# A change to a kernel

A Trainium2 kernel in raw Bass. Each change is traced through the code before it is run; then its result is given, and at the end why.

## The inputs

From the reference program:

~~~python
D_MODEL = 1024
BATCH = 1
SEQ = 512
DEPTH = 2
EPS = 1e-6
GM_WIDTH = 512
GM_GROUPS = 4
GM_GROUP_DIM = GM_WIDTH // GM_GROUPS
GM_CHUNK = 128
SSM_INNER = 1024
SSM_HEAD_DIM = 64
SSM_HEADS = SSM_INNER // SSM_HEAD_DIM
SSM_GROUPS = 2
SSM_STATE = 128
SSM_CONV = 4
SSM_CONV_DIM = SSM_INNER + 2 * SSM_GROUPS * SSM_STATE
SSM_CHUNK = 128
DA_HEADS = 4
DA_HEAD_DIM = 64
DA_V_DIM = 2 * DA_HEAD_DIM
DA_QK_WIDTH = DA_HEADS * 2 * DA_HEAD_DIM
DA_WIDTH = DA_HEADS * DA_V_DIM
ROPE_DIM = DA_HEAD_DIM // 4
ROPE_THETA = 500000.0
Q_BLOCK = 128
N_BRANCH = 3
IN_SIZES = (GM_WIDTH, GM_WIDTH, SSM_INNER, SSM_CONV_DIM, SSM_HEADS, DA_QK_WIDTH, DA_QK_WIDTH, DA_WIDTH, N_BRANCH * D_MODEL)
IN_DIM = sum(IN_SIZES)
FFN_DIM = 2816
FFN_CONV = 3
GROUP_WIDTH = D_MODEL // 2
D_MIX = 3 * GROUP_WIDTH
BLOCK = 128
RMS_EPS = 1e-6
NEG_INF = -1e30
MLA_HEADS = 8
MLA_NOPE_DIM = 64
MLA_ROPE_DIM = 32
MLA_QK_DIM = MLA_NOPE_DIM + MLA_ROPE_DIM
MLA_V_DIM = 64
MLA_Q_LORA = 256
MLA_KV_LORA = 128
def setup_inputs(seed=0):
    out = dict(first_inputs(seed))
    for name, value in second_inputs(seed + 1).items():
        if name != "x":
            out[name + "_2"] = value
    return out
def setup_inputs(seed=0):
    import zlib
    import numpy as np
    out = dict(_drawn_inputs(seed))
    spreads = {}
    factors = {'gm_v_norm_g': 3.641,
     'ssm_conv_b': 2.909,
     'da_lambda': 5.764,
     'ffn_conv_b': 2.833,
     'norm_g_2': 4.779,
     'mla_q_a_norm_2': 25.238,
     'mla_kv_a_norm_2': 27.442,
     'mla_q_norm_2': 24.798,
     'mla_k_norm_2': 25.443,
     'swa_q_norm_2': 39.779,
     'swa_k_norm_2': 39.856,
     'swa_sinks_2': 62.272}
    for name, (base, spread) in spreads.items():
        noise = np.random.default_rng([zlib.crc32(name.encode()), seed]).standard_normal(out[name].shape)
        drawn = base * np.exp(spread * noise) if base else spread * noise
        out[name] = jnp.asarray(drawn.astype(out[name].dtype))
    for name, factor in factors.items():
        out[name] = (out[name] * factor).astype(out[name].dtype)
    return out
~~~

## The kernel

This version passes the check below. Parts that the changes do not touch are left out, as marked.

~~~python
from contextlib import ExitStack
import numpy as np
import concourse.bass as bass
from concourse import mybir
F32 = mybir.dt.float32
F32R = mybir.dt.float32r
ALU = mybir.AluOpType
ACT = mybir.ActivationFunctionType
AX = mybir.AxisListType
P = 128
SEQ = 512
D = 1024
DEPTH = 2
TT = SEQ // P
KD = D // P
EPS = 1e-6
NEG = -1e30
GM_W, GM_G = 512, 4
SSM_I, SSM_H, SSM_P, SSM_N, SSM_G, SSM_K = 1024, 16, 64, 128, 2, 4
SSM_C = SSM_I + 2 * SSM_G * SSM_N
DA_H, DA_D = 4, 64
# ... lines 22 to 28 left out
MLA_H, MLA_NOPE, MLA_ROPE, MLA_V, Q_LORA, KV_LORA = 8, 64, 32, 64, 256, 128
MLA_QK = MLA_NOPE + MLA_ROPE
SWA_H, SWA_KV, SWA_D = 8, 2, 64
GROUP = 512
LAT = Q_LORA + KV_LORA + MLA_ROPE
B_GMLA = LAT
B_CONV = B_GMLA + GROUP
B_SWA = B_CONV + 4 * GROUP
SWA_COLS = (SWA_H + 2 * SWA_KV) * SWA_D
B_GSWA = B_SWA + SWA_COLS
# ... lines 39 to 41 left out
BANKS = 4
# ... lines 43 to 49 left out
        self.at, self.total = {}, 0
    def take(self, name, n):
        self.at[name] = self.total
        self.total += n
# ... lines 54 to 59 left out
def wait(eng, sem, value):
    if isinstance(value, int) and value <= 0:
        return
    eng.wait_ge(sem, value)
# ... lines 64 to 76 left out
    alibi = np.where((dist >= 0) & (dist < P), -slopes[:, None, None] * dist.astype(f)[None], NEG).astype(f)
# ... lines 78 to 83 left out
def program(nc, t, out, depth=DEPTH, depth2=DEPTH):
    with ExitStack() as ctx:
# ... lines 86 to 92 left out
        def S(name):
            if name not in sems:
                sems[name] = ctx.enter_context(nc.semaphore(name))
            return sems[name]
# ... lines 97 to 117 left out
        eps = sb("eps", [P, 1])
# ... lines 119 to 131 left out
        def cut(n, shape=None, **kw):
# ... lines 133 to 135 left out
        def at(off, n, shape=None, **kw):
            a = arena[:, off:off + n]
            return a.rearrange(shape, **kw) if shape else a
        def parts_at(name, off, n):
            return over(name, arena_at + 4 * off, [P, n, SEQ], F32R)
        pg = ctx.enter_context(nc.psum_tensor("pg", [P, BANKS, SEQ], F32))
# ... lines 142 to 237 left out
        for name, slabs, units in [("dt", 1, 1), ("xbc", 12, 12), ("nb1", 12, 12), ("gu", 4, 4), ("gate_a", 8, 8), ("a", 8, 8), ("qkv", 12, 12),
                                   ("gate_b", 8, 8), ("b", 8, 8), ("gate_c", 8, 8), ("c", 8, 8), ("out", 8, 8), ("up", 44, 44), ("down", 24, 8)]:
# ... lines 240 to 293 left out
        lat = at(0, TT * LAT, "p (t c) -> p t c", t=TT)
        alibi = at(0, 2048, "p (h k) -> p h k", h=SWA_H)
        swn = at(2048, TT * SWA_COLS, "p (t c) -> p t c", t=TT)
        y2 = at(5120, 4096, "p (i s) -> p i s", i=8)
        yconv = at(9216, 2048, "p (i s) -> p i s", i=4)
        lat_val = at(11264, 1536, "p (i s) -> p i s", i=3)
        lat_lo = parts_at("lat_lo", 11264, 3)
        lat_hi = parts_at("lat_hi", 12800, 3)
        qh = at(14336, 3072, "p (t h d) -> p t h d", t=TT, d=MLA_QK)
# ... lines 303 to 308 stand in the diff
        pt = at(11264, 2 * PT_AT[TT], "p (b n) -> p b n", b=2)
        e2 = [sq[:, 0, :], sq[:, 1, :], rms[:, :]]
        kd = [conv_in[:, 3, 4 + 256 * i:260 + 256 * i] for i in range(2)] + [at(26624 + 256 * i, 256) for i in range(2)]
        cv_h, cv_row = conv_in[:, 1, 4:4 + SEQ], conv_in[:, 2, 4:4 + SEQ]
        swa_sq = [at(0, 2048, "p (t h d) -> p t h d", t=TT, d=SWA_D), at(26624, 512, "p (t h d) -> p t h d", t=TT, d=SWA_D)]
        SWA_HEADS = [slice(0, SWA_H), slice(SWA_H, SWA_H + SWA_KV)]
        qts = at(14336, 2048, "p (j s) -> p j s", j=4)
        kts = at(16384, 1024, "p (j s) -> p j s", j=2)
        pts = at(17408, 2048, "p (b n) -> p b n", b=2)
        lg = at(23552, 2048, "p (b n) -> p b n", b=2)
        y2_val = [y2[:, i, :] for i in range(4)] + [yconv[:, i, :] for i in range(4)] + [y2[:, 4 + i, :] for i in range(4)]
# ... lines 320 to 330 stand in the diff
        PM2.take("lat_t", 3)
        STEPS2 = MLA_H * TT
        FILLS = STEPS2 // 2
        PV_AT = [5, 9, 13]
        for g in range(FILLS):
# ... lines 336 to 341 left out
            PM2.take(("score", 2 * g), 1)
            PM2.take(("score", 2 * g + 1), 1)
            if g >= 1:
                PM2.take(("w_t", 2 * g - 2), 1)
# ... lines 346 to 356 stand in the diff
                PM2.take(("s_w_t", h - 1), 2)
        PM2.take(("s_pv", SWA_H // 2 - 1), 1)
        PM2.take("sums_next", 1)
# ... lines 360 to 370 stand in the diff
        def slab_words2(s):
            if s < v_swa:
                return 2 * LAT
            if v_swa + 4 <= s < v_g1:
# ... lines 375 to 383 left out
        hi_done, split_done, slab_done, rows_done = S("hi_done"), S("split_done"), S("slab_done"), S("rows_done")
        bank_free = [S(f"bank_free{i}") for i in range(BANKS)]
        pm_ready = S("pm_ready")
# ... lines 387 to 389 left out
        def first_load(sp, s, before, dst, src):
            wait(sp, slab_done, before - (before - 1 - s) % RAW)
            sp.dma_start(dst, src).then_inc(first_landed[s], 16)
        def load(sp, s, m, it, dst, src):
            wait(sp, slab_done, count(s - RAW + 1, m, it))
            sp.dma_start(dst, src).then_inc(landed[s % RAW], 16)
# ... lines 396 to 401 left out
        def split_hi(act, s, m, it, n=SLAB):
            if s >= RAW:
                wait(act, landed[s % RAW], count(16 * (s // RAW), 4 * m, it))
            wait(act, slab_done, count(s - HI + 1, m, it))
# ... lines 406 to 408 left out
        def split_lo(dve, s, m, it, n=SLAB):
            wait(dve, hi_done, count(s + 1, m, it))
# ... lines 411 to 416 left out
        def take_bank(pe, u, m, it):
            wait(pe, bank_free[u % BANKS], count(u // BANKS, m // BANKS, it))
            return pg[:, u % BANKS, :]
        def slab_t(pe, s, u, m, it, a_hi, a_lo, kk, first=True, last=True, mu=None, ready=None):
            wait(pe, split_done, count(s + 1, m, it))
            bank = take_bank(pe, u, m if mu is None else mu, it) if first else pg[:, u % BANKS, :]
            hi = w_hi[:, s % HI, 0:kk * P].rearrange("p (k n) -> p k n", k=kk)
            lo = low_view(s, kk, P)
            for k in range(kk):
                if ready is not None:
                    ready(k)
                done = mm3(bank, hi[:, k, :], lo[:, k, :], a_hi(k), a_lo(k), first and k == 0, last and k == kk - 1)
            done.then_inc(slab_done, 1)
        def slab_n(pe, s, u, a_hi, a_lo, n, slabs, kk, j, ready=None):
# ... lines 431 to 436 left out
            for tt in range(TT):
                if j == 0:
                    take_bank(pe, u + tt, 0, 0)
                for k in range(kk):
                    kt = kk * j + k
                    done = mm3(pg[:, (u + tt) % BANKS, 0:n], a_hi(kt)[:, tt * P:(tt + 1) * P],
# ... lines 443 to 447 left out
        def slabs_n(pe, s, u, a_hi, a_lo, n, slabs, kk, ready=None):
# ... lines 449 to 458 left out
        def take_pm(pe, i):
            wait(pe, pm_free[i % 4], i // 4)
            return pmb(i)
# ... lines 462 to 466 left out
        def transposes(pe, use, parts):
            bank = take_pm(pe, use)
            for dst, src in parts(bank):
                done = nc.tensor.transpose(dst, src, ident[0:src.shape[0], 0:src.shape[0]])
# ... lines 471 to 488 left out
        def norm_sums_pe(pe, j, use):
            bank = take_pm(pe, use)
            pe.wait_ge(S("sq_added"), (KD - 1) * (j + 1))
            for tt in range(TT):
                done = nc.tensor.matmul(bank[:, tt:tt + 1], sq_sum[:, tt * P:(tt + 1) * P], ones[:, 0:1], start=True, stop=True)
# ... lines 494 to 497 left out
        def norm_spread_pe(pe, use):
            bank = take_pm(pe, use)
            for tt in range(TT):
                done = nc.tensor.matmul(bank[:, tt * P:(tt + 1) * P], norm_inv[:, tt:tt + 1].broadcast_to([P, P]), ident, start=True, stop=True)
# ... lines 502 to 534 left out
        def unit_left(eng, u, m=0, it=0):
            wait(eng, bank_free[u % BANKS], count(u // BANKS + 1, m // BANKS, it))
        def unit_filled(eng, s, u, m=0, it=0):
            wait(eng, slab_done, count(s + 1, m, it))
            return pg[:, u % BANKS, :]
# ... lines 540 to 564 left out
        def _(act):
# ... lines 566 to 582 left out
            with act.Fori(0, depth) as l:
# ... lines 584 to 649 left out
                def gates(dst, s, u, first, n, func):
                    for i in range(first, first + n):
                        nc.scalar.activation(dst[:, i, :], unit_filled(act, s + i, u + i), func).then_inc(bank_free[(u + i) % BANKS], 1)
# ... lines 653 to 699 left out
                for n in range(FILLS1):
# ... lines 701 to 722 left out
                    if LAG <= n < STEPS + LAG:
# ... lines 724 to 728 left out
                        for kt in range(qi + 1):
                            done = nc.scalar.activation(wt(h, kt)[:, (qi - kt) * P:(qi - kt + 1) * P], bank[:, kt * P:(kt + 1) * P], ACT.Copy)
                        done.then_inc(pm_free[u % 4], 1)
                    if n < STEPS:
# ... lines 733 to 735 left out
                        for m in range(2):
                            u, o = PM[("score", n)] + m, 8 * n + 2 * m
                            act.wait_ge(S("neg_max"), 2 * n + m + 1)
                            nc.scalar.activation(ee[n % 3][:, m, 0:(qi + 1) * P], pmb(u)[:, 0:(qi + 1) * P], ACT.Exp,
                                                 bias=sst[:, o + 1:o + 2], scale=DA_D ** -0.5,
# ... lines 741 to 747 left out
                chain(nc.scalar.activation(sub_sum[:, 0:DA_H - 1, :].rearrange("p h t -> p (h t)"), sub_sum[:, 0:DA_H - 1, :].rearrange("p h t -> p (h t)"), ACT.Sqrt,
                                           bias=eps[:, :], scale=1.0 / P))
# ... lines 750 to 770 left out
                def up(it):
                    for v in range(2):
                        for b in range(2):
# ... lines 774 to 778 left out
                            nc.scalar.activation(facc[:, j, :], conv_in[:, j, 4:4 + SEQ], ACT.Identity, bias=fconv_b[:, bass.ds(i, 1)],
                                                 scale=fconv_w[:, i, 2:3]).then_inc(S("f_tap"), 1)
# ... lines 781 to 792 left out
            with act.Fori(0, depth2) as l:
# ... lines 794 to 803 left out
                for tt in range(TT):
                    bank = rows_filled(act, v_lat + 3, n_lat, tt, 0)
                    nc.scalar.activation(lat[:, tt, :], bank[:, 0:LAT], ACT.Copy).then_inc(bank_free[(n_lat + tt) % BANKS], 1)
# ... lines 807 to 814 left out
                nc.scalar.activation(small2[:, 12:16], small2[:, 4:8], ACT.Sqrt, bias=eps[:, :], scale=1.0 / KV_LORA).then_inc(S("lat_rms"), 1)
                def swa_in(a, c0, n):
                    for tt in range(TT):
                        u = n_swa + 4 * a + tt
                        bank = rows_filled(act, v_swa + 4 * a + 3, n_swa + 4 * a, tt, 1 + a)
                        nc.scalar.activation(swn[:, tt, c0:c0 + n], bank[:, 0:n], ACT.Copy).then_inc(bank_free[u % BANKS], 1)
# ... lines 821 to 824 left out
                for i in range(3):
                    u = PM2["lat_t"] + i
                    g = g_qa[:, i:i + 1] if i < 2 else g_kva
                    nc.scalar.activation(lat_val[:, i, :], pm_filled(act, u), ACT.Identity, scale=g).then_inc(pm_free[u % 4], 1)
# ... lines 829 to 832 left out
                def gates(first, n):
                    for i in range(first, first + n):
                        dst = yconv[:, i, :] if i < 4 else y2[:, i - 4, :]
                        nc.scalar.activation(dst, unit_filled(act, gate_slab(i), gate_unit(i)), ACT.Silu).then_inc(bank_free[gate_unit(i) % BANKS], 1)
                        hi_ahead2(gate_slab(i))
                gates(0, GATES_FIRST)
                u = n_hd
                for j, (kk, n) in enumerate(HEADS_KN):
                    for tt in range(TT):
                        bank = rows_filled(act, v_hd + j, n_hd + TT * j, tt, 3 + j)
                        if j < 2:
                            nc.scalar.activation(qh[:, tt].rearrange("p h d -> p (h d)")[:, 512 * j:512 * j + n], bank[:, 0:n], ACT.Copy)\
                                .then_inc(bank_free[u % BANKS], 1)
                        else:
                            parts = bank.rearrange("p (h d) -> p h d", d=MLA_NOPE + MLA_V)
                            hs = slice(4 * (j - 2), 4 * (j - 2) + 4)
                            nc.scalar.activation(kh[:, tt, hs, 0:MLA_NOPE], parts[:, :, 0:MLA_NOPE], ACT.Copy)
# ... lines 850 to 870 stand in the diff
                        nc.scalar.activation(qkt[0:MLA_QK, h % 2, i, :], pm_filled(act, u)[0:MLA_QK, :], ACT.Identity, scale=g_cols[0:MLA_QK, i:i + 1])\
                            .then_inc(pm_free[u % 4], 1)
                def exponentials(n):
                    u, w, o = PM2[("score", n)], (n % TT + 1) * P, 128 + 4 * n
                    if n >= 3:
                        act.wait_ge(pm_ready, PM2[("w_t", n - 3)] + 1)
                    act.wait_ge(S("neg_max"), n + 1)
                    nc.scalar.activation(e2[n % 3][:, 0:w], pmb(u)[:, 0:w], ACT.Exp, bias=st2[:, o + 1:o + 2], scale=MLA_QK ** -0.5,
                                         accum_out=st2[:, o + 2:o + 3]).then_inc(pm_free[u % 4], 1)
                def weights_in(n):
                    h, qi, u = n // TT, n % TT, PM2[("w_t", n)]
                    if h >= 2:
                        act.wait_ge(pm_ready, PM2[("pv", h // 2 - 1)] + 1)
                    bank = pm_filled(act, u)
                    for kt in range(qi + 1):
                        o = PT_AT[kt] + (qi - kt) * P
                        done = nc.scalar.activation(pt[:, h % 2, o:o + P], bank[:, kt * P:(kt + 1) * P], ACT.Copy)
                    done.then_inc(pm_free[u % 4], 1)
                for g in range(FILLS):
                    if g % 2 == 0:
                        heads_in(g // 2)
                    if g == FILLS - 1:
                        for i in range(6):
                            u = PM2["swa_t"] + i
                            if i < 4:
# ... lines 896 to 905 stand in the diff
                            weights_in(n - 2)
                        exponentials(n)
                    hi_ahead2(v_fill + g)
                    if g == SWA_NORM:
                        act.wait_ge(S("kh_ready"), 1)
                        for sq_v, hs in zip(swa_sq, SWA_HEADS):
                            nc.scalar.activation(sq_v, swn[:, :, SWA_D * hs.start:SWA_D * hs.stop].rearrange("p t (h d) -> p t h d", d=SWA_D), ACT.Square)\
                                .then_inc(S("swa_sq"), 1)
# ... lines 914 to 921 stand in the diff
                        act.wait_ge(S("s_max"), h + 1)
                        for b in range(TT):
                            ks = slice(256 * b + (P if b == 0 else 0), 256 * b + 256)
# ... lines 925 to 934 stand in the diff
                        k = h - 1
                        if k >= 2:
                            act.wait_ge(pm_ready, PM2[("s_pv", k // 2 - 1)] + 1)
                        for a, (c0, n) in enumerate(((0, 3 * P), (3 * P, 4 * P))):
# ... lines 939 to 949 left out
        def _(dve):
# ... lines 951 to 955 left out
            nc.vector.memset(eps[:, :], EPS).then_inc(setup, 1)
# ... lines 957 to 967 left out
            nc.vector.reciprocal(norm_inv[:, :], norm_rms[:, :]).then_inc(S("inv_ready"), 1)
            dve.wait_ge(S("gains_landed"), 32)
            layer_end(dve, 1)
            with dve.Fori(0, depth) as l:
# ... lines 972 to 978 left out
                nc.vector.tensor_scalar(dt_t, unit_filled(dve, s_dt, u_dt)[0:SSM_H, :], dt_b[0:SSM_H, :], None, ALU.add)\
                    .then_inc(bank_free[u_dt % BANKS], 1)
# ... lines 981 to 1243 left out
                def down(it):
                    for j in range(4):
# ... lines 1246 to 1250 left out
                        nc.vector.tensor_tensor(x_t[:, k, :], x_t[:, k, :], unit_filled(dve, s, u_dn + j, 12, it), ALU.add)\
                            .then_inc(bank_free[(u_dn + j) % BANKS], 1)
# ... lines 1253 to 1259 left out
            with dve.Fori(0, depth2) as l:
                def lo_ahead2(s):
                    if s + LEAD < SL2_END:
                        split_lo(dve, s + LEAD, 0, 0, slab_words2(s + LEAD))
# ... lines 1264 to 1282 left out
                for s in range(v_swa + 4, v_gt):
                    lo_ahead2(s)
                splits = iter(range(v_gt, v_fill))
                def chain_split(ins):
                    chain(ins)
# ... lines 1288 to 1302 stand in the diff
                    r1, r2 = v[:, :, :, MLA_NOPE:MLA_NOPE + 16], v[:, :, :, MLA_NOPE + 16:MLA_QK]
                    for b, (r, w) in enumerate([(r1, cos), (r2, sin), (r2, cos), (r1, sin)]):
                        chain(nc.vector.tensor_tensor(rt[:, b], r, w, ALU.mult))
                    chain(nc.vector.tensor_tensor(r1, rt[:, 0], rt[:, 1], ALU.subtract))
                    if a == 0:
                        chain(nc.vector.tensor_tensor(r2, rt[:, 2], rt[:, 3], ALU.add))
                    else:
                        nc.vector.tensor_tensor(r2, rt[:, 2], rt[:, 3], ALU.add).then_inc(S("mla_rot"), 1)
                for s in splits:
                    lo_ahead2(s)
                def swa_norm(part):
                    if part == 0:
                        dve.wait_ge(S("swa_sq"), 2)
                        sums = st2[:, 64:104].rearrange("p (t h) -> p t h", t=TT)
                        for sq_v, hs in zip(swa_sq, SWA_HEADS):
                            nc.vector.tensor_reduce(sums[:, :, hs], sq_v, AX.X, ALU.add).then_inc(S("swa_ssq"), 1)
# ... lines 1319 to 1321 left out
                    else:
                        tt = part - 2
                        v = swn[:, tt, 0:640].rearrange("p (h d) -> p h d", d=SWA_D)
                        chain(nc.vector.tensor_tensor(v, v, bc64(st2[:, 64 + 10 * tt:74 + 10 * tt]), ALU.mult))
                        dst = kd[tt].rearrange("p (k b d) -> p k b d", k=2, b=2)
# ... lines 1327 to 1344 stand in the diff
                                unit_left(dve, gate_unit(j))
                        nc.vector.tensor_tensor(yconv[:, i, :], yconv[:, i, :], cv_row, ALU.mult).then_inc(S("cv_free"), 1)
                def maximum(n):
                    qi, o = n % TT, 128 + 4 * n
                    bank = pm_filled(dve, PM2[("score", n)])
# ... lines 1350 to 1352 left out
                    nc.vector.tensor_scalar(st2[:, o + 1:o + 2], st2[:, o:o + 1], -MLA_QK ** -0.5, None, ALU.mult).then_inc(S("neg_max"), 1)
                def weights(n):
# ... lines 1355 to 1357 left out
                    nc.vector.tensor_scalar(e2[n % 3][:, 0:w], e2[n % 3][:, 0:w], st2[:, o + 3:o + 4], None, ALU.mult).then_inc(S("w_ready"), 1)
                def gated(j):
                    u = PM2[("pv", j)]
                    unit_left(dve, gate_unit(4 + j))
                    nc.vector.tensor_tensor(y2[:, j, :], y2[:, j, :], pm_filled(dve, u), ALU.mult).then_inc(pm_free[u % 4], 1)
                def y_high(i):
                    nc.vector.tensor_copy(y2_hi[i], y2_val[i]).then_inc(S("y_hi_done"), 1)
                for g in range(FILLS):
# ... lines 1366 to 1369 left out
                    weights(2 * g)
                    weights(2 * g + 1)
                    if g == FILLS - 1:
                        for j in range(MLA_H // 2 - 1):
# ... lines 1374 to 1389 stand in the diff
                dve.wait_ge(S("alibi_landed"), 16)
                for h in range(SWA_H + 2):
                    if h < SWA_H:
                        o = 256 + 32 * h
# ... lines 1394 to 1404 stand in the diff
                            gated(MLA_H // 2 - 1)
                            pm_left(dve, PM2[("pv", MLA_H // 2 - 1)])
                            y_high(MLA_H // 2 - 1)
                        pm_left(dve, u)
                        nc.vector.tensor_reduce(st2[:, o:o + 1], row[:, P:256], AX.X, ALU.max)
                        chain(nc.vector.tensor_reduce(st2[:, o + 1:o + 4], row[:, 256:1024].rearrange("p (b n) -> p b n", b=3), AX.X, ALU.max))
                        nc.vector.tensor_scalar(st2[:, o + 4:o + 8], st2[:, o:o + 4], sinks[:, h:h + 1], -1.0, ALU.max, ALU.mult).then_inc(S("s_max"), 1)
                    if 1 <= h <= SWA_H:
# ... lines 1413 to 1417 left out
                        for b in range(TT):
                            ks = slice(256 * b + (P if b == 0 else 0), 256 * b + 256)
                            nc.vector.tensor_scalar(lg[:, k % 2, ks], lg[:, k % 2, ks], st2[:, o + 16 + b:o + 17 + b], None, ALU.mult).then_inc(S("s_w_ready"), 1)
                    if h >= 3 and h % 2 == 1:
                        j = (h - 1) // 2 - 1
                        u = PM2[("s_pv", j)]
                        dve.wait_ge(S("swa_gates"), 1)
                        nc.vector.tensor_tensor(y2[:, 4 + j, :], y2[:, 4 + j, :], pm_filled(dve, u), ALU.mult).then_inc(pm_free[u % 4], 1)
# ... lines 1426 to 1494 left out
        def _(pe):
            pe.wait_ge(S("c_landed"), 16)
            for j in range(2 * TT):
# ... lines 1498 to 1500 left out
                for i in range(4):
                    done = nc.tensor.transpose(pg[:, j % 4, i * P:(i + 1) * P], x_in[:, tt, (4 * half + i) * P:(4 * half + i + 1) * P], ident)
                done.then_inc(S("x_tp"), 1)
            layer_end(pe, 1)
            hh, hl = h_parts(h_hi), h_parts(h_lo)
            with pe.Fori(0, depth) as l:
# ... lines 1507 to 1531 left out
                for g in range(GM_G):
# ... lines 1533 to 1535 left out
                    else:
                        bank = take_pm(pe, PM["cb"] + g - SSM_G)
                        for c in range(TT):
                            cs = slice(c * P, (c + 1) * P)
                            done = nc.tensor.matmul(bank[:, cs], xb[:, 8 + g - SSM_G, cs], xb[:, 10 + g - SSM_G, cs], start=True, stop=True)
# ... lines 1541 to 1543 left out
                for g in range(GM_G):
                    bank = take_pm(pe, PM["gm_mix"] + g)
                    for c in range(TT):
                        done = nc.tensor.matmul(bank[:, c * P:(c + 1) * P], gv[:, c, g * P:(g + 1) * P], wt_gm[:, g, :], start=True, stop=True)
# ... lines 1548 to 1551 left out
                for p in range(PAIRS + 1):
# ... lines 1553 to 1562 left out
                    if p >= 1:
                        bank = take_pm(pe, PM[("y_diag", p - 1)])
                        for h in (2 * p - 2, 2 * p - 1):
                            pe.wait_ge(S("decay_cb"), h + 1)
                            for c in range(TT):
                                done = nc.tensor.matmul(bank[:, c * P + 64 * (h % 2):c * P + 64 * (h % 2) + 64], seg[:, h % 4, c, :],
# ... lines 1569 to 1601 left out
                def by_v(h):
# ... lines 1603 to 1605 left out
                    for kt in range(TT):
                        done = nc.tensor.matmul(bank[:, kt * P:SEQ], qkv[:, kt, 1024 + h * P:1024 + (h + 1) * P],
                                                wt(h, kt), start=kt == 0, stop=kt == TT - 1)
                    done.then_inc(pm_ready, 1)
                def sub_sums(use, heads):
                    bank = take_pm(pe, use)
                    for a, h in enumerate(heads):
                        pe.wait_ge(S("sub_sq"), h + 1)
                        for tt in range(TT):
                            done = nc.tensor.matmul(bank[:, TT * a + tt:TT * a + tt + 1], sub_sq[:, h, tt * P:(tt + 1) * P], ones[:, :], start=True, stop=True)
                    done.then_inc(pm_ready, 1)
                def sub_spread(h):
                    bank = take_pm(pe, PM["sub_spread"] + h)
                    for tt in range(TT):
                        done = nc.tensor.matmul(bank[:, tt * P:(tt + 1) * P], sub_inv[:, h, tt:tt + 1].broadcast_to([P, P]), ident, start=True, stop=True)
# ... lines 1621 to 1687 left out
            with pe.Fori(0, depth2) as l:
# ... lines 1689 to 1695 left out
                for i in range(GATES_FIRST):
                    slab_t(pe, gate_slab(i), gate_unit(i), 0, 0, hh, hl, KD)
                pe.wait_ge(S("lat_split"), 3)
                u = n_hd
                for j, (kk, n) in enumerate(HEADS_KN):
# ... lines 1701 to 1707 stand in the diff
                        transposes(pe, PM2[("qk_t", h)] + i, lambda k: [(k[0:MLA_QK, tt * P:(tt + 1) * P], v[:, tt, h, :]) for tt in range(TT)])
                def weights_t(n):
                    pe.wait_ge(S("w_ready"), n + 1)
                    transposes(pe, PM2[("w_t", n)], lambda bank: [(bank[:, kt * P:(kt + 1) * P], e2[n % 3][:, kt * P:(kt + 1) * P])
                                                                  for kt in range(n % TT + 1)])
                def by_v(j):
# ... lines 1714 to 1721 stand in the diff
                for g in range(FILLS):
                    def between(k):
                        if k == 3 and g in PV_AT:
                            by_v(PV_AT.index(g))
# ... lines 1726 to 1739 left out
                    for n in (2 * g, 2 * g + 1):
                        h, qi = n // TT, n % TT
                        nc.tensor.matmul(take_pm(pe, PM2[("score", n)])[:, 0:(qi + 1) * P], qkt[0:MLA_QK, h % 2, 0, qi * P:(qi + 1) * P],
                                         qkt[0:MLA_QK, h % 2, 1, 0:(qi + 1) * P], start=True, stop=True).then_inc(pm_ready, 1)
# ... lines 1744 to 1758 stand in the diff
                        todo = [(b, kb) for b in (2 * a, 2 * a + 1) for kb in range(2) if b + kb > 0]
                        transposes(pe, PM2[("s_w_t", h)] + a, lambda bank: [(bank[:, P * i:P * i + P], lg[:, h % 2, 256 * b + P * kb:256 * b + P * kb + P])
                                                                           for i, (b, kb) in enumerate(todo)])
                def s_by_v(j):
                    bank = take_pm(pe, PM2[("s_pv", j)])
# ... lines 1764 to 1779 stand in the diff
                        if k == 3 and h >= 3 and h % 2 == 1:
                            s_by_v(h // 2 - 1)
                        if k == 1 and h == SWA_H:
                            s_weights_t(h - 1)
# ... lines 1784 to 1794 stand in the diff
                    for f in [f for f, step in enumerate(OUT_STEP) if step == h]:
                        if f == 0:
                            pe.wait_ge(S("y_split"), 8)
                        slab_t(pe, v_out1 + f, n_out1 + f, 0, 0, lambda k: y2_hi[k], lambda k: y2_lo[k], 8, ready=between)
# ... lines 1799 to 1805 left out
            for j in range(8):
                tt, half = j // 2, j % 2
                wait(pe, S("o_left"), j - 3)
                for i in range(4):
                    done = nc.tensor.transpose(pg[:, j % 4, i * P:(i + 1) * P], x_t[:, 4 * half + i, tt * P:(tt + 1) * P], ident)
                done.then_inc(S("o_tp"), 1)
        @block.sync
        def _(sp):
# ... lines 1814 to 1817 left out
            def load_params(loads, sem):
                for dst, src in loads:
                    sp.dma_start(dst, src, allow_slow_non_contiguous=True).then_inc(sem, 16)
# ... lines 1821 to 1823 left out
            def clear(turn):
                sp.wait_ge(S("layer_done"), 4)
                for run in runs:
                    sp.sem_clear(run)
                sp.sem_inc(layer_go, 1)
# ... lines 1829 to 1836 left out
            w_in, w2 = t["w_in"], t["w_in_2"]
            for tt in range(TT):
                sp.dma_start(x_in[:, tt, :], t["x"][0, tt * P:(tt + 1) * P, :]).then_inc(S(f"x_landed{tt}"), 16)
                if tt == 0:
                    sp.dma_start(c_pack[:, :], t["c_pack"]).then_inc(S("c_landed"), 16)
                    for a, name in enumerate(("attn_norm_g", "norm_g_2")):
                        sp.dma_start(g_norm[:, a, :, :], t[name].rearrange("l (t p) -> p l t", p=P), allow_slow_non_contiguous=True).then_inc(S("gains_landed"), 16)
# ... lines 1844 to 1888 left out
            def second_block(l):
                def block2(s, m, it, w, r, kk, c, n):
                    load(sp, s, m, it, raw_view(s, kk, n), w_block(w, l, r, kk * P, c, n))
# ... lines 1892 to 1896 left out
                def gate_loads(first, last):
                    for i in range(first, last):
                        block2(gate_slab(i), 0, 0, w2, 0, KD, (B_CONV + 3 * GROUP, B_GMLA)[i // 4] + P * (i % 4), P)
                gate_loads(0, GATES_FIRST)
                block2(v_hd, 0, 0, t["mla_w_qb_2"], 0, 2, 0, 512)
# ... lines 1902 to 1914 stand in the diff
                    block2(v_out2 + j, 0, 0, t["w_out_2"], 8 * P, 4, P * j, P)
            if depth > 1:
                with sp.Fori(0, depth - 1) as l:
                    first_block(l)
# ... lines 1919 to 1930 left out
            for tt in range(TT):
                sp.wait_ge(S("o_left"), 2 * tt + 2)
                sp.dma_start(out[0, tt * P:(tt + 1) * P, :], arena[:, 1024 * tt:1024 * tt + 1024]).then_inc(S("o_stored"), 16)
            sp.wait_ge(S("o_stored"), 16 * TT)
# ... lines 1935 to 1956 left out
~~~

## The check

Each version is built for the chip and then run in the instruction-level simulator with its race detector on. The run must end, and the outputs must be finite and agree with the reference within bounds. A version can fail by a data race, a semaphore race, a deadlock, NaN or inf, wrong values, a read of memory that it has not written, or a refusal by the build. The simulator fills memory that was never written with NaN and refuses most reads of bytes that still belong to an earlier tile.

## Change 1, to the kernel above

~~~diff
--- before.py
+++ after.py
@@ -303,6 +303,7 @@
         vh = at(17408, 2048, "p (t h d) -> p t h d", t=TT, h=MLA_H)
         kh = at(22528, 3072, "p (t h d) -> p t h d", t=TT, d=MLA_QK)
         sq2 = at(19456, 3072)
+        mla_sq = [sq2, at(11264, 3072)]
         st2 = rinv[:, :]
         qkt = at(19456, 2048, "p (b c s) -> p b c s", b=2, c=2)
         PT_AT = [sum(SEQ - P * j for j in range(kt)) for kt in range(TT + 1)]
@@ -320,11 +321,11 @@
         y2_parts = parts_at("y2_lo", 5120, 12)
         y2_hi = [part[:, i, :] for part, n in ((parts_at("y2_hi_mla", 19456, 4), 4), (parts_at("y2_hi_cv", 21504, 2), 2), (parts_at("y2_hi_cv2", 25600, 2), 2),
                                                (parts_at("y2_hi_swa", 11264, 4), 4)) for i in range(n)]
-        Y_ORDER = [4, 5, 6, 0, 1, 2, 7, 3, 8, 9, 10, 11]
+        Y_ORDER = [4, 5, 6, 7, 0, 1, 2, 3, 8, 9, 10, 11]
         y2_lo = [y2_parts[:, i, :] for i in (0, 1, 2, 3, 8, 9, 10, 11, 4, 5, 6, 7)]
-        GATES_FIRST = 1
+        GATES_FIRST, GATES_MID = 1, 6
         SL2, UN2, PM2 = Schedule(), Schedule(), Schedule()
-        for name, slabs, units in [("lat", 4, 4), ("swa", 8, 8), ("gates_first", GATES_FIRST, GATES_FIRST), ("heads", 4, 16), ("gates", 8 - GATES_FIRST, 8 - GATES_FIRST), ("fill", MLA_H * TT // 2, MLA_H * TT // 2), ("out1", 8, 8), ("out2", 8, 8)]:
+        for name, slabs, units in [("lat", 4, 4), ("swa", 8, 8), ("gates_first", GATES_FIRST, GATES_FIRST), ("heads", 4, 16), ("gates", GATES_MID, GATES_MID), ("fill", MLA_H * TT // 2, MLA_H * TT // 2), ("gate_last", 1, 1), ("out1", 8, 8), ("out2", 8, 8)]:
             SL2.take(name, slabs)
             UN2.take(name, units)
         PM2.take("spread", 1)
@@ -346,11 +347,15 @@
                 PM2.take(("w_t", 2 * g - 1), 1)
         PM2.take(("w_t", STEPS2 - 2), 1)
         PM2.take(("w_t", STEPS2 - 1), 1)
-        PM2.take(("s_score", 0), 2)
+        def take_scores(first):
+            for a in range(2):
+                for h in (first, first + 1):
+                    PM2.take(("s_score", h, a), 1)
+        take_scores(0)
         PM2.take(("pv", MLA_H // 2 - 1), 1)
         for h in range(SWA_H + 1):
-            if 1 <= h < SWA_H:
-                PM2.take(("s_score", h), 2)
+            if h % 2 == 0 and 2 <= h < SWA_H:
+                take_scores(h)
             if h >= 3 and h % 2 == 1:
                 PM2.take(("s_pv", h // 2 - 1), 1)
             if h >= 1:
@@ -360,11 +365,13 @@
         v_lat, v_swa, v_hd, v_gt, v_fill, v_out1, v_out2 = (SL2[n] for n in ("lat", "swa", "heads", "gates", "fill", "out1", "out2"))
         n_lat, n_swa, n_hd, n_gt, n_fill, n_out1, n_out2 = (UN2[n] for n in ("lat", "swa", "heads", "gates", "fill", "out1", "out2"))
         v_g1, n_g1 = SL2["gates_first"], UN2["gates_first"]
+        v_gl, n_gl = SL2["gate_last"], UN2["gate_last"]
         SL2_END = SL2.total
+        CONV_FILLS = 12
         def gate_slab(i):
-            return v_g1 + i if i < GATES_FIRST else v_gt + i - GATES_FIRST
+            return v_g1 + i if i < GATES_FIRST else v_gt + i - GATES_FIRST if i < 7 else v_gl
         def gate_unit(i):
-            return n_g1 + i if i < GATES_FIRST else n_gt + i - GATES_FIRST
+            return n_g1 + i if i < GATES_FIRST else n_gt + i - GATES_FIRST if i < 7 else n_gl
         HEADS_KN = [(2, 512), (2, 256), (1, 512), (1, 512)]
         SWA_NORM = 3
         OUT_STEP = [1, 2, 3, 4, 5, 6, 7, 8]
@@ -850,21 +857,23 @@
                             nc.scalar.activation(vh[:, tt, hs, :], parts[:, :, MLA_NOPE:], ACT.Copy).then_inc(bank_free[u % BANKS], 1)
                         u += 1
                     hi_ahead2(v_hd + j)
+                for i in range(4):
+                    unit_left(act, n_hd + 4 + i)
+                nc.scalar.activation(mla_sq[0], qh.rearrange("p t h d -> p (t h d)"), ACT.Square).then_inc(S("mla_sq"), 1)
                 nc.scalar.activation(kh[:, :, :, MLA_NOPE:MLA_QK], lat[:, :, LAT - MLA_ROPE:LAT].unsqueeze(2).broadcast_to([P, TT, MLA_H, MLA_ROPE]), ACT.Copy)\
                     .then_inc(S("kh_ready"), 1)
-                for i in range(4):
-                    unit_left(act, n_hd + 4 + i)
-                nc.scalar.activation(sq2, qh.rearrange("p t h d -> p (t h d)"), ACT.Square).then_inc(S("mla_sq"), 1)
-                gates(GATES_FIRST, 1)
                 act.wait_ge(S("kh_ready"), 1)
                 for i in range(8):
                     unit_left(act, n_hd + 8 + i)
-                act.wait_ge(S("mla_ssq"), 1)
-                nc.scalar.activation(sq2, kh.rearrange("p t h d -> p (t h d)"), ACT.Square).then_inc(S("mla_sq"), 1)
-                gates(GATES_FIRST + 1, 1)
-                act.wait_ge(S("mla_ssq"), 2)
-                nc.scalar.activation(st2[:, 0:64], st2[:, 0:64], ACT.Sqrt, bias=eps[:, :], scale=1.0 / MLA_QK).then_inc(S("mla_rms"), 1)
-                gates(GATES_FIRST + 2, 6 - GATES_FIRST)
+                act.wait_ge(slab_done, v_hd + 4)
+                nc.scalar.activation(mla_sq[1], kh.rearrange("p t h d -> p (t h d)"), ACT.Square).then_inc(S("mla_sq"), 1)
+                for a in range(2):
+                    act.wait_ge(S("mla_ssq"), a + 1)
+                    nc.scalar.activation(st2[:, 32 * a:32 * a + 32], st2[:, 32 * a:32 * a + 32], ACT.Sqrt, bias=eps[:, :], scale=1.0 / MLA_QK)\
+                        .then_inc(S("mla_rms"), 1)
+                    if a == 0:
+                        gates(GATES_FIRST, 1)
+                gates(GATES_FIRST + 1, GATES_MID - 1)
                 def heads_in(h):
                     for i in range(2):
                         u = PM2[("qk_t", h)] + i
@@ -896,10 +905,10 @@
                                 nc.scalar.activation(qts[:, i, :], pm_filled(act, u), ACT.Identity, scale=g_cols[:, 2:3]).then_inc(pm_free[u % 4], 1)
                             else:
                                 nc.scalar.activation(kts[:, i - 4, :], pm_filled(act, u), ACT.Copy).then_inc(pm_free[u % 4], 1)
-                    if g % 4 in (0, 3):
-                        if g % 4 == 0:
-                            wait(act, S("cv_free"), g // 4)
-                        dst = cv_h if g % 4 == 0 else y2[:, 4 + g // 4, :]
+                    if g % 3 == 0 or g >= CONV_FILLS:
+                        if 3 <= g < CONV_FILLS:
+                            unit_left(act, n_fill + g - 1)
+                        dst = cv_h if g < CONV_FILLS else y2[:, 4 + g - CONV_FILLS, :]
                         nc.scalar.activation(dst, unit_filled(act, v_fill + g, n_fill + g), ACT.Copy).then_inc(bank_free[(n_fill + g) % BANKS], 1)
                     for n in (2 * g, 2 * g + 1):
                         if g >= 1:
@@ -914,8 +923,12 @@
                     if g == SWA_NORM + 2:
                         act.wait_ge(S("swa_ssq"), 2)
                         nc.scalar.activation(st2[:, 64:104], st2[:, 64:104], ACT.Sqrt, bias=eps[:, :], scale=1.0 / SWA_D).then_inc(S("swa_rms"), 1)
+                gates(7, 1)
                 weights_in(STEPS2 - 2)
                 weights_in(STEPS2 - 1)
+                for i in range(CONV_FILLS, FILLS):
+                    unit_left(act, n_fill + i)
+                nc.scalar.activation(y2[:, 4:8, :], y2[:, 4:8, :], ACT.Silu).then_inc(S("swa_gates"), 1)
                 for h in range(SWA_H + 1):
                     if h < SWA_H:
                         o = 256 + 32 * h
@@ -925,10 +938,6 @@
                             nc.scalar.activation(lg[:, h % 2, ks], lg[:, h % 2, ks], ACT.Exp, bias=st2[:, o + 4 + b:o + 5 + b],
                                                  accum_out=st2[:, o + 8 + b:o + 9 + b])
                         nc.scalar.activation(st2[:, o + 12:o + 16], st2[:, o + 4:o + 8], ACT.Exp, bias=sinks[:, h:h + 1]).then_inc(S("s_exp"), 1)
-                    if h == 0:
-                        for i in range(4):
-                            unit_left(act, n_fill + 4 * i + 3)
-                        nc.scalar.activation(y2[:, 4:8, :], y2[:, 4:8, :], ACT.Silu).then_inc(S("swa_gates"), 1)
                     for f in [f for f, step in enumerate(OUT_STEP) if step == h]:
                         hi_ahead2(v_out1 + f)
                     if h >= 1:
@@ -1288,15 +1297,14 @@
                     lo_ahead2(next(splits))
                 for a in range(2):
                     dve.wait_ge(S("mla_sq"), a + 1)
-                    nc.vector.tensor_reduce(st2[:, 32 * a:32 * a + 32], sq2.rearrange("p (h d) -> p h d", d=MLA_QK), AX.X, ALU.add).then_inc(S("mla_ssq"), 1)
-                    lo_ahead2(next(splits))
-                dve.wait_ge(S("mla_rms"), 1)
-                chain(nc.vector.reciprocal(st2[:, 0:64], st2[:, 0:64]))
+                    nc.vector.tensor_reduce(st2[:, 32 * a:32 * a + 32], mla_sq[a].rearrange("p (h d) -> p h d", d=MLA_QK), AX.X, ALU.add).then_inc(S("mla_ssq"), 1)
                 rt = sq2[:, 0:2048].rearrange("p (a t h f) -> p a t h f", a=4, t=TT, f=MLA_ROPE // 2)
                 cos = rope_b[:, 0].unsqueeze(2).broadcast_to([P, TT, MLA_H, MLA_ROPE // 2])
                 sin = rope_b[:, 1].unsqueeze(2).broadcast_to([P, TT, MLA_H, MLA_ROPE // 2])
                 for a, v in enumerate((qh, kh)):
                     vf = v.rearrange("p t h d -> p (t h) d")
+                    dve.wait_ge(S("mla_rms"), a + 1)
+                    chain(nc.vector.reciprocal(st2[:, 32 * a:32 * a + 32], st2[:, 32 * a:32 * a + 32]))
                     chain_split(nc.vector.tensor_tensor(vf, vf, st2[:, 32 * a:32 * a + 32].unsqueeze(2).broadcast_to([P, 32, MLA_QK]), ALU.mult))
                     vr = vf[:, :, MLA_NOPE:]
                     chain_split(nc.vector.tensor_tensor(vr, vr, g_mla[:, a, MLA_NOPE:].unsqueeze(1).broadcast_to([P, 32, MLA_ROPE]), ALU.mult))
@@ -1327,18 +1335,18 @@
                         nc.vector.tensor_tensor(dst, v[:, 8:10, :].unsqueeze(2).broadcast_to([P, 2, 2, SWA_D]),
                                                 g_swa.unsqueeze(1).unsqueeze(1).broadcast_to([P, 2, 2, SWA_D]), ALU.mult).then_inc(S("swa_kd"), 1)
                 def conv_tile(i, part):
-                    u = n_fill + 4 * i
+                    u = n_fill + 3 * i
                     rows = conv_in[:, 0, 4:4 + SEQ]
                     if part == 0:
                         unit_left(dve, u)
-                        nc.vector.tensor_tensor(rows, unit_filled(dve, v_fill + 4 * i + 2, u + 2), cv_h, ALU.mult).then_inc(bank_free[(u + 2) % BANKS], 1)
+                        nc.vector.tensor_tensor(rows, unit_filled(dve, v_fill + 3 * i + 2, u + 2), cv_h, ALU.mult).then_inc(bank_free[(u + 2) % BANKS], 1)
                         unit_left(dve, u + 2)
                         chain(nc.vector.tensor_scalar(cv_row, rows, cw2[:, i, 2:3], None, ALU.mult))
                     elif part == 1:
                         for a in (1, 2):
                             chain(nc.vector.scalar_tensor_tensor(cv_row, conv_in[:, 0, 4 - a:4 - a + SEQ], cw2[:, i, 2 - a:3 - a], cv_row, ALU.mult, ALU.add))
                     else:
-                        nc.vector.tensor_tensor(cv_row, cv_row, unit_filled(dve, v_fill + 4 * i + 1, u + 1), ALU.mult).then_inc(bank_free[(u + 1) % BANKS], 1)
+                        nc.vector.tensor_tensor(cv_row, cv_row, unit_filled(dve, v_fill + 3 * i + 1, u + 1), ALU.mult).then_inc(bank_free[(u + 1) % BANKS], 1)
                         unit_left(dve, u + 1)
                         if i == 0:
                             for j in range(4):
@@ -1374,16 +1382,18 @@
                             pm_left(dve, PM2[("pv", j)])
                             y_high(j)
                     lo_ahead2(v_fill + g)
-                    if g % 4 == 2:
-                        conv_tile(g // 4, 0)
-                    if g % 4 == 3:
-                        conv_tile(g // 4, 1)
-                        conv_tile(g // 4, 2)
-                        dve.wait_ge(S("cv_free"), g // 4 + 1)
-                        y_high(4 + g // 4)
+                    if g % 3 == 2 and g < CONV_FILLS:
+                        conv_tile(g // 3, 0)
+                    if g % 3 == 0 and 3 <= g <= CONV_FILLS:
+                        i = g // 3 - 1
+                        conv_tile(i, 1)
+                        conv_tile(i, 2)
+                        dve.wait_ge(S("cv_free"), i + 1)
+                        y_high(4 + i)
                     for part, late in enumerate((1, 3, 4, 5, 6, 7)):
                         if g == SWA_NORM + late:
                             swa_norm(part)
+                lo_ahead2(v_gl)
                 def out_tile(s, u, j):
                     lo_ahead2(s)
                     nc.vector.tensor_tensor(x_t[:, j, :], x_t[:, j, :], unit_filled(dve, s, u), ALU.add).then_inc(bank_free[u % BANKS], 1)
@@ -1394,11 +1404,11 @@
                         row, bias = lg[:, h % 2, :], alibi[:, h, :]
                         if h >= 2:
                             dve.wait_ge(pm_ready, PM2[("s_w_t", h - 2)] + 2)
-                        u = PM2[("s_score", h)]
+                        u = PM2[("s_score", h, 0)]
                         bank = pm_filled(dve, u)
                         nc.vector.scalar_tensor_tensor(row[:, P:256], bank[:, P:256], SWA_D ** -0.5, bias[:, P:256], ALU.mult, ALU.add)
                         nc.vector.scalar_tensor_tensor(row[:, 256:512], bank[:, 256:512], SWA_D ** -0.5, bias, ALU.mult, ALU.add).then_inc(pm_free[u % 4], 1)
-                        u += 1
+                        u = PM2[("s_score", h, 1)]
                         nc.vector.scalar_tensor_tensor(row[:, 512:1024].rearrange("p (b n) -> p b n", b=2), pm_filled(dve, u).rearrange("p (b n) -> p b n", b=2),
                                                        SWA_D ** -0.5, bias.unsqueeze(1).broadcast_to([P, 2, 256]), ALU.mult, ALU.add).then_inc(pm_free[u % 4], 1)
                         if h == 0:
@@ -1701,7 +1711,7 @@
                     first = 0 if j < 2 else 2
                     slabs_n(pe, v_hd + j, u, lambda k: lat_hi[:, first + k, :], lambda k: lat_lo[:, first + k, :], n, 1, kk)
                     u += TT
-                for i in range(GATES_FIRST, 8):
+                for i in range(GATES_FIRST, 7):
                     slab_t(pe, gate_slab(i), gate_unit(i), 0, 0, hh, hl, KD)
                 def heads_t(h):
                     for i, v in enumerate((qh, kh)):
@@ -1714,8 +1724,8 @@
                     bank = take_pm(pe, PM2[("pv", j)])
                     for n in range(8 * j, 8 * j + 8):
                         pm_left(pe, PM2[("w_t", n)])
-                    for a in range(2):
-                        for kt in range(TT):
+                    for kt in range(TT):
+                        for a in range(2):
                             done = nc.tensor.matmul(bank[64 * a:64 * a + 64, kt * P:SEQ], vh[:, kt, 2 * j + a, :],
                                                     pt[:, a, PT_AT[kt]:PT_AT[kt + 1]], start=kt == 0, stop=kt == TT - 1)
                     done.then_inc(pm_ready, 1)
@@ -1744,15 +1754,17 @@
                     if g >= 1:
                         weights_t(2 * g - 2)
                         weights_t(2 * g - 1)
-                def s_scores(h):
-                    r = slice(64 * (h % 2), 64 * (h % 2) + 64)
+                def s_scores(first):
                     for a in range(2):
-                        bank = take_pm(pe, PM2[("s_score", h)] + a)
+                        banks = [take_pm(pe, PM2[("s_score", h, a)]) for h in (first, first + 1)]
                         for b in (2 * a, 2 * a + 1):
                             k0 = max(b - 1, 0)
-                            done = nc.tensor.matmul(bank[:, 256 * (b % 2) + (P if b == 0 else 0):256 * (b % 2) + 256], qts[r, h // 2, b * P:(b + 1) * P],
-                                                    kts[r, h // 4, k0 * P:(b + 1) * P], start=True, stop=True)
-                        done.then_inc(pm_ready, 1)
+                            for h, bank in zip((first, first + 1), banks):
+                                r = slice(64 * (h % 2), 64 * (h % 2) + 64)
+                                done = nc.tensor.matmul(bank[:, 256 * (b % 2) + (P if b == 0 else 0):256 * (b % 2) + 256], qts[r, h // 2, b * P:(b + 1) * P],
+                                                        kts[r, h // 4, k0 * P:(b + 1) * P], start=True, stop=True)
+                                if b == 2 * a + 1:
+                                    done.then_inc(pm_ready, 1)
                 def s_weights_t(h):
                     pe.wait_ge(S("s_w_ready"), TT * (h + 1))
                     for a in range(2):
@@ -1764,16 +1776,16 @@
                     for h in (2 * j, 2 * j + 1):
                         for a in range(2):
                             pm_left(pe, PM2[("s_w_t", h)] + a)
-                    for h in (2 * j, 2 * j + 1):
-                        i = 0
-                        vc = (SWA_H + SWA_KV + h // 4) * SWA_D
-                        for b in range(TT):
-                            for kb in range(2):
-                                if b + kb == 0:
-                                    continue
+                    i = 0
+                    for b in range(TT):
+                        for kb in range(2):
+                            if b + kb == 0:
+                                continue
+                            for h in (2 * j, 2 * j + 1):
+                                vc = (SWA_H + SWA_KV + h // 4) * SWA_D
                                 done = nc.tensor.matmul(bank[64 * (h % 2):64 * (h % 2) + 64, b * P:(b + 1) * P], swn[:, b - 1 + kb, vc:vc + SWA_D],
                                                         pts[:, h % 2, P * i:P * i + P], start=kb == 0 or b == 0, stop=kb == 1)
-                                i += 1
+                            i += 1
                     done.then_inc(pm_ready, 1)
                 for h in range(SWA_H + 1):
                     def between(k):
@@ -1784,11 +1796,12 @@
                         if k == 4 and h == SWA_H:
                             s_by_v(SWA_H // 2 - 1)
                     if h == 0:
+                        slab_t(pe, v_gl, n_gl, 0, 0, hh, hl, KD)
                         weights_t(STEPS2 - 2)
                         weights_t(STEPS2 - 1)
                         for i in range(6):
                             pm_left(pe, PM2["swa_t"] + i)
-                    if h < SWA_H:
+                    if h < SWA_H and h % 2 == 0:
                         s_scores(h)
                     if h == 0:
                         by_v(MLA_H // 2 - 1)
@@ -1902,13 +1915,15 @@
                 block2(v_hd + 1, 0, 0, t["mla_w_qb_2"], 0, 2, 512, 256)
                 for a in range(2):
                     block2(v_hd + 2 + a, 0, 0, t["mla_w_kvb_2"], 0, 1, 512 * a, 512)
-                gate_loads(GATES_FIRST, 8)
+                gate_loads(GATES_FIRST, 7)
                 for i in range(4):
-                    if i == 3:
-                        sp.wait_ge(S("swa_ssq"), 2)
-                        sp.dma_start(alibi, t["c_alibi"]).then_inc(S("alibi_landed"), 16)
-                    for j in range(4):
-                        block2(v_fill + 4 * i + j, 0, 0, w2, 0, KD, (B_CONV + GROUP * j if j < 3 else B_GSWA) + P * i, P)
+                    for j in range(3):
+                        block2(v_fill + 3 * i + j, 0, 0, w2, 0, KD, B_CONV + GROUP * j + P * i, P)
+                sp.wait_ge(S("swa_ssq"), 2)
+                sp.dma_start(alibi, t["c_alibi"]).then_inc(S("alibi_landed"), 16)
+                for i in range(4):
+                    block2(v_fill + CONV_FILLS + i, 0, 0, w2, 0, KD, B_GSWA + P * i, P)
+                gate_loads(7, 8)
                 for j in range(KD):
                     block2(v_out1 + j, 0, 0, t["w_out_2"], 0, 8, P * j, P)
                 for j in range(KD):
~~~

### Trace

1. Hunks in order.
- Layout: `mla_sq = [sq2, at(11264, 3072)]`.
- Schedule: `Y_ORDER` reordered; `GATES_MID` 6; gate 7 becomes `gate_last` after `fill`, in SL2 and UN2.
- PM2: `s_score` is keyed by (h, a) and taken for two heads at once.
- Names: `v_gl`, `n_gl`, `CONV_FILLS`, and the `gate_slab` and `gate_unit` maps.
- ACT: MLA squares reordered, `mla_rms` raised twice; fills copied at g = 0, 3, 6, 9 and 12..15; `gates(7, 1)` and the Silu moved ahead of the SWA loop.
- DVE: reductions from `mla_sq[a]`, a reciprocal per half; conv tiles every three fills; `lo_ahead2(v_gl)`; `s_score` lookups.
- PE: gates up to 7; `by_v`, `s_scores` and `s_by_v` interleaved; slab `v_gl` at h = 0.
- SP: loads reordered.

2. Does `mla_sq[1]`, words 11264..14336, overwrite live bytes? It covers `lat_lo` (11264..12800) and `lat_hi` (12800..14336), read by the heads matmuls. `act.wait_ge(slab_done, v_hd + 4)` stands before the Square, after the last heads slab. `pt` starts at the same word, but ACT waits for `mla_ssq` 2 before it goes on to the fills. Closed.

3. Can the split reciprocal cross the root? ACT roots `st2[:, 0:32]` after `mla_ssq` 1 and `st2[:, 32:64]` after 2. DVE waits `mla_rms` a + 1 and touches only half a. `rt` lies over `sq2`, whose reduction finished before `mla_rms` 1. Both squares precede ACT's wait on `mla_ssq`, so no cycle arises. Closed.

4. Does `splits` run out? It holds six slabs now. `chain_split` draws two per half, four in all, and `for s in splits` takes the other two. ACT's gates cover 1, then 2..6, and gate 7 later; PE does `range(GATES_FIRST, 7)` and then `v_gl`. SP loads gates 1..6, twelve conv slabs, four SWA gates, gate 7: the SL2 order. Closed.

5. Conv, trip g = 3: ACT writes `cv_h` after `unit_left(act, n_fill + 2)`, the increment of the DVE product that read `cv_h` at g = 2. DVE then runs parts 1 and 2 of tile 0. Unit `n_fill + 1` is freed at DVE g = 3 and wanted again by PE at fill 5. Middle trip, tile 1: units 3, 4, 5; unit 4 is freed at g = 6 and wanted at fill 8. Last trip, g = 12: tile 3 frees unit 10, wanted at fill 14. The `y_high` order is 4, 5, 6, 7 at g = 3, 6, 9, 12, then 0, 1, 2 at g = 15, then 3, as in `Y_ORDER`. Closed. What else uses words 25600..26624 at g = 9 and 12 is not in the printed lines.

6. Accumulation: `by_v` alternates a = 0 and a = 1, on partitions 0..63 and 64..127 of one bank. The Trainium skill's PSUM page says a first matmul clears bits only over the quadrants it writes, so groups in different quadrants are independent. The same holds for `s_by_v`, whose `i += 1` follows both heads. In `s_scores` the two heads use different row groups but different banks, which satisfies that page's rule on row tiles. Closed.

7. Gate 7: ACT's `gates(7, 1)` needs slab `v_gl`. PE issues it first at h = 0; its unit `n_fill + 16` needs `n_fill + 12`, freed by ACT at g = 12. `gated(3)` waits `unit_left(dve, gate_unit(7))`. Closed.

8. PM2 numbering, with B the first score use:
- B: (0,0); B+1: (1,0); B+2: (0,1); B+3: (1,1)
- B+4: pv 3
- h = 1: B+5, B+6 are `s_w_t` 0
- h = 2: B+7 (2,0); B+8 (3,0); B+9 (2,1); B+10 (3,1); then B+11, B+12 are `s_w_t` 1

PE raises `pm_ready` in this order for each pair of scores, since the inner loop is over heads. `take_pm(pe, i)` waits `pm_free[i % 4]` to reach `i // 4`, that is, for use i - 4 to be freed.

9. First trip. B+3 needs B-1, which is `w_t` 31, freed by `weights_in(31)` on ACT; that needs pv 2 and the transposes of `w_t` 31. B+4 needs (0,0), freed by DVE at h = 0. B+5 needs (1,0), freed by DVE at h = 1. Does DVE reach h = 1's reads? The wait there is under `if h >= 2`, so yes. B+6 needs (0,1), freed at h = 0. The first pair passes.

10. Second pair. B+7 needs (1,1), freed at DVE h = 1; B+8 needs pv 3, freed by `gated(3)`; B+9 and B+10 need `s_w_t` 0, copied out by ACT at h = 1. PE therefore issues all four score uses. DVE h = 2 waits `PM2[("s_w_t", 0)] + 2`, met, then frees (2,0) and (2,1), and scales the weights of head 1 under `1 <= h`, raising `s_w_ready` to 8.

11. `s_weights_t(1)` on PE: `s_w_ready` 8 is met. a = 0 takes B+11, which needs B+7 = (2,0), freed at DVE h = 2. a = 1 takes B+12, which needs B+8 = (3,0). Who frees (3,0)? Only DVE at h = 3, by the `scalar_tensor_tensor` of `row[:, 256:512]` with `.then_inc(pm_free[u % 4], 1)` for `u = PM2[("s_score", 3, 0)]`.

12. Can DVE reach that line? At h = 3 it first executes `dve.wait_ge(pm_ready, PM2[("s_w_t", h - 2)] + 2)`, that is `pm_ready` >= B + 13, which includes the increment of use B+12. That increment comes from PE's transposes for `s_w_t` 1, a = 1, which wait for (3,0) to be freed by DVE behind this very wait. PE waits for DVE and DVE waits for PE.

13. Can another path meet either wait? Later `pm_ready` increments come from PE uses past B+12. The exact PE line calling `s_weights_t(1)` is left out, but the number B+12 is fixed by the printed PM2 takes, and any position needs the same free. Calling B+13 or later first would need `pm_free` turns not yet reached, or would break the counts. Before the change, (3,0) was taken only after `s_w_t` 1, so the ring of four never held head 3's scores in front of it.

14. Remaining places: `alibi` loads after `swa_ssq` 2, raised at DVE g = 4, while SP needs it only before fill 12; no cycle. The Silu follows `unit_left` on fills 12..15, all ACT's own copies. Closed.

15. Weighing: steps 2 to 7 and 14 show no earlier fault in the printed lines. Steps 11 and 12 give a wait cycle that holds on every schedule, in the first pass of the second block's layer loop, at SWA head 3. The forecast is a deadlock: PE stuck on `pm_free` for use B+12, DVE stuck on `pm_ready` at h = 3, ACT then waiting on `s_max` 4.

Verdict before the run: it deadlocks (chance of passing: 3 in 100).

### Result

The version deadlocked.

~~~text
DeadlockException: Deadlock detected!
simulate(): machine quiescent with 27 timeline(s) still parked — deadlock:
  core 0 I-11611: parked on SemWait { wait: SyncWait { sync_type: semaphore, id: 112, ant_name: Some("slab_done"), wait_mode: sem_ge_imm, wait_value: Some(43), wait_reg: None }, receive_overhead_ns: 0 }
  core 0 I-1885: parked on SemWait { wait: SyncWait { sync_type: semaphore, id: 118, ant_name: Some("pm_ready"), wait_mode: sem_ge_imm, wait_value: Some(106), wait_reg: None }, receive_overhead_ns: 8 }
  core 0 I-4433: parked on SemWait { wait: SyncWait { sync_type: semaphore, id: 118, ant_name: Some("pm_ready"), wait_mode: sem_ge_imm, wait_value: Some(106), wait_reg: None }, receive_overhead_ns: 11 }
  core 0 I-4876: parked on SemWait { wait: SyncWait { sync_type: semaphore, id: 203, ant_name: Some("y_hi_done"), wait_mode: sem_ge_imm, wait_value: Some(9), wait_reg: None }, receive_overhead_ns: 35 }
[cut]
~~~

## Trying a fix

Steps 11 and 12 found it. `Some("pm_ready")` with `wait_value: Some(106)` is B + 13 with B = 93, the wait for `("s_w_t", 1)`. The list is cut before any `pm_free` entry. This repair lets DVE free `("s_score", 3, 0)` first, so `lg` gets a third row, over words 22528..23552 of the spent `kh`.

~~~diff
--- before.py
+++ after.py
@@ -317,5 +317,5 @@
         kts = at(16384, 1024, "p (j s) -> p j s", j=2)
         pts = at(17408, 2048, "p (b n) -> p b n", b=2)
-        lg = at(23552, 2048, "p (b n) -> p b n", b=2)
+        lg = at(22528, 3072, "p (b n) -> p b n", b=3)
         y2_val = [y2[:, i, :] for i in range(4)] + [yconv[:, i, :] for i in range(4)] + [y2[:, 4 + i, :] for i in range(4)]
         y2_parts = parts_at("y2_lo", 5120, 12)
@@ -936,5 +936,5 @@
                         for b in range(TT):
                             ks = slice(256 * b + (P if b == 0 else 0), 256 * b + 256)
-                            nc.scalar.activation(lg[:, h % 2, ks], lg[:, h % 2, ks], ACT.Exp, bias=st2[:, o + 4 + b:o + 5 + b],
+                            nc.scalar.activation(lg[:, h % 3, ks], lg[:, h % 3, ks], ACT.Exp, bias=st2[:, o + 4 + b:o + 5 + b],
                                                  accum_out=st2[:, o + 8 + b:o + 9 + b])
                         nc.scalar.activation(st2[:, o + 12:o + 16], st2[:, o + 4:o + 8], ACT.Exp, bias=sinks[:, h:h + 1]).then_inc(S("s_exp"), 1)
@@ -1402,7 +1402,7 @@
                     if h < SWA_H:
                         o = 256 + 32 * h
-                        row, bias = lg[:, h % 2, :], alibi[:, h, :]
-                        if h >= 2:
-                            dve.wait_ge(pm_ready, PM2[("s_w_t", h - 2)] + 2)
+                        row, bias = lg[:, h % 3, :], alibi[:, h, :]
+                        if h >= 3:
+                            dve.wait_ge(pm_ready, PM2[("s_w_t", h - 3)] + 2)
                         u = PM2[("s_score", h, 0)]
                         bank = pm_filled(dve, u)
@@ -1428,5 +1428,5 @@
                         for b in range(TT):
                             ks = slice(256 * b + (P if b == 0 else 0), 256 * b + 256)
-                            nc.vector.tensor_scalar(lg[:, k % 2, ks], lg[:, k % 2, ks], st2[:, o + 16 + b:o + 17 + b], None, ALU.mult).then_inc(S("s_w_ready"), 1)
+                            nc.vector.tensor_scalar(lg[:, k % 3, ks], lg[:, k % 3, ks], st2[:, o + 16 + b:o + 17 + b], None, ALU.mult).then_inc(S("s_w_ready"), 1)
                     if h >= 3 and h % 2 == 1:
                         j = (h - 1) // 2 - 1
@@ -1770,5 +1770,5 @@
                     for a in range(2):
                         todo = [(b, kb) for b in (2 * a, 2 * a + 1) for kb in range(2) if b + kb > 0]
-                        transposes(pe, PM2[("s_w_t", h)] + a, lambda bank: [(bank[:, P * i:P * i + P], lg[:, h % 2, 256 * b + P * kb:256 * b + P * kb + P])
+                        transposes(pe, PM2[("s_w_t", h)] + a, lambda bank: [(bank[:, P * i:P * i + P], lg[:, h % 3, 256 * b + P * kb:256 * b + P * kb + P])
                                                                            for i, (b, kb) in enumerate(todo)])
                 def s_by_v(j):
~~~

At h = 3 DVE now waits only for `s_w_t` 0, so it frees (3,0) and use B + 12 can run; heads 5 and 7 follow the same pattern with `s_w_t` 2 and 4. The three rows end at word 25600, where `y2_hi_cv2` starts, and begin where `y2_hi_cv` ends. The risk is a left-out line that uses `lg` or words 22528..23552, or a later fault that the deadlock hid. The printed layout makes the first unlikely. Chance of passing: 85 in 100.

The patched version passed the check.

The run confirms that with a third `lg` row the paired scores finish (the patched version was not run on a chip). It cures the fault and keeps the pairing, for 1024 more words. "waits only for `s_w_t` 0" is loose by one wait: `pm_filled` also waits for (3,0). B = 93 counts left-out takes. Taking (3,1) after `s_w_t` 1 is another place to mend, untried.

## Why change 1 failed

The rule, from `take_pm` and the four banks: a use of the ring must not wait on a bank whose release waits on that use. A release may wait on uses up to three after its own, and here it waited on the fourth. Before the change head 3's scores were taken after `s_w_t` 1, which protected the ring. A chip would hang too, since the cycle is of semaphore waits alone (not run).

The trace in hindsight. The forecast was right, and by the right cause: steps 11 and 12 decided it. One false step: step 15, "ACT then waiting on `s_max` 4". At h = 2 ACT still has the second half of `s_w_t` 1 to copy, which needs `pm_ready` B + 13, so it stops there (likely the second wait at 106) before it reaches h = 3. Steps 11 and 13 rested on the left-out call of `s_weights_t(1)`; the waits at 106 agree with it. Step 5 left the use of words 25600..26624 open; the deadlock did not settle it, and the patched version passed with those words used as the change has them.

To carry over. When uses of a ring of N banks are renumbered, write out for each use the one N earlier (four here), and check that its release does not stand behind a wait for the use itself or for a later one.
